# Moving the last expert-query head pair into the first pick round, and re-pacing the dense-input rounds

A Trainium2 kernel in raw Bass, reviewed for correctness before it was run.

## The reference

~~~python
import math
import jax, jax.numpy as jnp
from jax import lax
import numpy as np
D_MODEL = 2048
BATCH = 1
SEQ = 256
DEPTH = 1
N_META = 16
SSM_WIDTH = D_MODEL // 2
SSM_GROUP = 16
SSM_GROUPS = SSM_WIDTH // SSM_GROUP
SSM_STATE = 64
DT_MIN = 1e-3
DT_MAX = 1e-1
HEAD_DIM = 128
N_HEADS = (D_MODEL // 2) // HEAD_DIM
N_KV_HEADS = 2
ATTN_WIDTH = N_HEADS * HEAD_DIM
KV_WIDTH = N_KV_HEADS * HEAD_DIM
WINDOW = 128
BLOCK = 128
N_BRANCH = 2
IN_COLS = SSM_WIDTH + ATTN_WIDTH + 2 * KV_WIDTH + N_BRANCH * D_MODEL
PEER_HEADS = 8
PEER_KEYS = 128
PEER_N_EXPERTS = PEER_KEYS * PEER_KEYS
PEER_QDIM = 256
PEER_TOPK = 16
PEER_TOKEN_BLOCK = 256
NORM_EPS = 1e-6
NEG_INF = -1e30
kernel_name = "hybrid_s5_swa_peer_encoder"
def rms_norm(x, g):
    xf = x.astype(jnp.float32)
    y = xf * lax.rsqrt(jnp.mean(xf * xf, axis=-1, keepdims=True) + NORM_EPS)
    return (y * g.astype(jnp.float32)).astype(x.dtype)
def _s5_discretize(lam_re, lam_im, log_dt, b_re, b_im):
    f32 = jnp.float32
    dt = jnp.exp(log_dt.astype(f32))[:, None]
    lr = lam_re.astype(f32)
    li = lam_im.astype(f32)
    mag = jnp.exp(lr * dt)
    a_re = mag * jnp.cos(li * dt)
    a_im = mag * jnp.sin(li * dt)
    den = lr * lr + li * li
    nr = a_re - 1.0
    ni = a_im
    coef_re = (nr * lr + ni * li) / den
    coef_im = (ni * lr - nr * li) / den
    br = b_re.astype(f32)
    bi = b_im.astype(f32)
    bb_re = coef_re[..., None] * br - coef_im[..., None] * bi
    bb_im = coef_re[..., None] * bi + coef_im[..., None] * br
    return a_re, a_im, bb_re, bb_im
def _complex_linear_combine(e1, e2):
    a1r, a1i, b1r, b1i = e1
    a2r, a2i, b2r, b2i = e2
    ar = a2r * a1r - a2i * a1i
    ai = a2r * a1i + a2i * a1r
    br = a2r * b1r - a2i * b1i + b2r
    bi = a2r * b1i + a2i * b1r + b2i
    return ar, ai, br, bi
def _s5_direction(u_g, a_re, a_im, bb_re, bb_im, c_re, c_im, reverse):
    bu_re = jnp.einsum('lgc,gpc->lgp', u_g, bb_re)
    bu_im = jnp.einsum('lgc,gpc->lgp', u_g, bb_im)
    ar = jnp.broadcast_to(a_re, bu_re.shape)
    ai = jnp.broadcast_to(a_im, bu_re.shape)
    _, _, h_re, h_im = lax.associative_scan(
        _complex_linear_combine, (ar, ai, bu_re, bu_im), reverse=reverse, axis=0)
    cr = c_re.astype(jnp.float32)
    ci = c_im.astype(jnp.float32)
    return jnp.einsum('lgp,gcp->lgc', h_re, cr) - jnp.einsum('lgp,gcp->lgc', h_im, ci)
def s5_mixer(u, lam_re, lam_im, log_dt, b_re, b_im, c_re, c_im, d_skip, w_glu, b_glu):
    f32 = jnp.float32
    L = u.shape[1]
    disc = [_s5_discretize(lam_re[r], lam_im[r], log_dt[r], b_re[r], b_im[r]) for r in range(2)]
    def per_seq(u_seq):
        ug = u_seq.astype(f32).reshape(L, SSM_GROUPS, SSM_GROUP)
        y_fwd = _s5_direction(ug, *disc[0], c_re[0], c_im[0], False)
        y_bwd = _s5_direction(ug, *disc[1], c_re[1], c_im[1], True)
        return (y_fwd + y_bwd).reshape(L, SSM_WIDTH)
    uf = u.astype(f32)
    y = lax.map(per_seq, uf) + d_skip.astype(f32) * uf
    y = jax.nn.gelu(y)
    y = y * jax.nn.sigmoid(y @ w_glu.astype(f32) + b_glu.astype(f32))
    return y.astype(u.dtype)
def _to_layout(t):
    pad = jnp.zeros((t.shape[0], BLOCK - N_META) + t.shape[2:], t.dtype)
    return jnp.concatenate([t[:, :N_META], pad, t[:, N_META:]], axis=1)
def _from_layout(t):
    return jnp.concatenate([t[:, :N_META], t[:, BLOCK:]], axis=1)
def _band(t, nb):
    tb = t.reshape((t.shape[0], nb, BLOCK) + t.shape[2:])
    widths = [(0, 0), (1, 1)] + [(0, 0)] * (tb.ndim - 2)
    tb = jnp.pad(tb, widths)
    return jnp.concatenate([tb[:, :-2], tb[:, 1:-1], tb[:, 2:]], axis=2)
def _alibi_slopes():
    s = 2.0 ** (-8.0 * np.arange(1, N_HEADS + 1) / N_HEADS)
    return jnp.asarray(s, dtype=jnp.float32)
def windowed_gqa(q, k, v, sink):
    f32 = jnp.float32
    bsz = q.shape[0]
    grp = N_HEADS // N_KV_HEADS
    qp = _to_layout(q * (HEAD_DIM ** -0.5))
    kp = _to_layout(k)
    vp = _to_layout(v)
    Lp = qp.shape[1]
    nb = Lp // BLOCK
    idx = jnp.arange(Lp, dtype=jnp.int32)
    is_meta = idx < N_META
    is_real = idx >= BLOCK
    valid = is_meta | is_real
    pos = jnp.where(is_real, idx - BLOCK + N_META, idx)
    qb = qp.reshape(bsz, nb, BLOCK, N_KV_HEADS, grp, HEAD_DIM)
    kb = _band(kp, nb)
    vb = _band(vp, nb)
    pos_q = pos.reshape(nb, BLOCK)
    pos_b = _band(pos[None], nb)[0]
    valid_b = _band(valid[None], nb)[0]
    meta_b = _band(is_meta[None], nb)[0]
    dist = jnp.abs(pos_q[:, :, None] - pos_b[:, None, :]).astype(f32)
    allowed = valid_b[:, None, :] & (~meta_b[:, None, :]) & (dist <= WINDOW)
    slopes = _alibi_slopes().reshape(N_KV_HEADS, grp)
    bias = -slopes[None, :, :, None, None] * dist[:, None, None]
    s_band = jnp.einsum('bnqkgd,bnskd->bnkgqs', qb, kb, preferred_element_type=f32)
    s_band = jnp.where(allowed[:, None, None], s_band + bias, NEG_INF)
    k_meta = k[:, :N_META]
    v_meta = v[:, :N_META]
    s_meta = jnp.einsum('bnqkgd,bmkd->bnkgqm', qb, k_meta, preferred_element_type=f32)
    sink_l = jnp.broadcast_to(sink.astype(f32).reshape(N_KV_HEADS, grp)[None, None, :, :, None, None],
                              s_meta.shape[:-1] + (1,))
    p = jax.nn.softmax(jnp.concatenate([s_band, s_meta, sink_l], axis=-1), axis=-1)
    p_band = p[..., :3 * BLOCK].astype(v.dtype)
    p_meta = p[..., 3 * BLOCK:3 * BLOCK + N_META].astype(v.dtype)
    out = (jnp.einsum('bnkgqs,bnskd->bnqkgd', p_band, vb)
           + jnp.einsum('bnkgqm,bmkd->bnqkgd', p_meta, v_meta))
    out = out.reshape(bsz, Lp, ATTN_WIDTH)
    return _from_layout(out)
def peer_ffn(h, w_q, sub_k1, sub_k2, u_emb, v_emb):
    f32 = jnp.float32
    bsz, L, D = h.shape
    ht = h.reshape(-1, D)
    T = ht.shape[0]
    half = PEER_QDIM // 2
    q = (ht @ w_q).reshape(T, PEER_HEADS, 2, half)
    s1 = jnp.einsum('thd,hnd->thn', q[:, :, 0], sub_k1, preferred_element_type=f32)
    s2 = jnp.einsum('thd,hnd->thn', q[:, :, 1], sub_k2, preferred_element_type=f32)
    v1, i1 = lax.top_k(s1, PEER_TOPK)
    v2, i2 = lax.top_k(s2, PEER_TOPK)
    cand = (v1[..., :, None] + v2[..., None, :]).reshape(T, PEER_HEADS, PEER_TOPK * PEER_TOPK)
    sc, ci = lax.top_k(cand, PEER_TOPK)
    e1 = jnp.take_along_axis(i1, ci // PEER_TOPK, axis=-1)
    e2 = jnp.take_along_axis(i2, ci % PEER_TOPK, axis=-1)
    eidx = e1 * PEER_KEYS + e2
    gate = jax.nn.softmax(sc, axis=-1)
    pad = (-T) % PEER_TOKEN_BLOCK
    nc = (T + pad) // PEER_TOKEN_BLOCK
    ht_p = jnp.pad(ht, ((0, pad), (0, 0))).reshape(nc, PEER_TOKEN_BLOCK, D)
    e_p = jnp.pad(eidx, ((0, pad), (0, 0), (0, 0))).reshape(nc, PEER_TOKEN_BLOCK, PEER_HEADS, PEER_TOPK)
    g_p = jnp.pad(gate, ((0, pad), (0, 0), (0, 0))).reshape(nc, PEER_TOKEN_BLOCK, PEER_HEADS, PEER_TOPK)
    def block(args):
        hc, ec, gc = args
        u = jnp.take(u_emb, ec, axis=0)
        a = jnp.einsum('cd,chkd->chk', hc, u, preferred_element_type=f32)
        w = (gc * jax.nn.gelu(a)).astype(hc.dtype)
        vv = jnp.take(v_emb, ec, axis=0)
        return jnp.einsum('chk,chkd->cd', w, vv).astype(hc.dtype)
    out = lax.map(block, (ht_p, e_p, g_p))
    return out.reshape(-1, D)[:T].reshape(bsz, L, D)
def setup_inputs(seed: int = 0) -> dict:
    key = jax.random.key(seed)
    ks = jax.random.split(key, 28)
    f32 = jnp.float32
    def nrm(k, shape, scale):
        return jax.random.normal(k, shape, f32) * scale
    G, P, C = SSM_GROUPS, SSM_STATE, SSM_GROUP
    n = jnp.arange(P, dtype=f32)
    return {
        "x": nrm(ks[0], (BATCH, SEQ, D_MODEL), 1.0),
        "meta_tokens": nrm(ks[1], (N_META, D_MODEL), 1.0),
        "norm_mix": 1.0 + nrm(ks[2], (DEPTH, D_MODEL), 0.05),
        "w_in": nrm(ks[3], (DEPTH, D_MODEL, IN_COLS), D_MODEL ** -0.5),
        "b_gate": nrm(ks[4], (DEPTH, N_BRANCH * D_MODEL), 0.02),
        "ssm_lam_re": -0.5 + nrm(ks[5], (DEPTH, 2, G, P), 0.01),
        "ssm_lam_im": math.pi * n + nrm(ks[6], (DEPTH, 2, G, P), 0.01),
        "ssm_log_dt": jax.random.uniform(ks[7], (DEPTH, 2, G), f32, math.log(DT_MIN), math.log(DT_MAX)),
        "ssm_b_re": nrm(ks[8], (DEPTH, 2, G, P, C), (2.0 * C) ** -0.5),
        "ssm_b_im": nrm(ks[9], (DEPTH, 2, G, P, C), (2.0 * C) ** -0.5),
        "ssm_c_re": nrm(ks[10], (DEPTH, 2, G, C, P), 0.5),
        "ssm_c_im": nrm(ks[11], (DEPTH, 2, G, C, P), 0.5),
        "ssm_d": nrm(ks[12], (DEPTH, SSM_WIDTH), 1.0),
        "ssm_w_glu": nrm(ks[13], (DEPTH, SSM_WIDTH, SSM_WIDTH), SSM_WIDTH ** -0.5),
        "ssm_b_glu": nrm(ks[14], (DEPTH, SSM_WIDTH), 0.02),
        "attn_sink": nrm(ks[15], (DEPTH, N_HEADS), 1.0),
        "w_proj_ssm": nrm(ks[16], (DEPTH, SSM_WIDTH, D_MODEL), SSM_WIDTH ** -0.5),
        "w_proj_attn": nrm(ks[17], (DEPTH, ATTN_WIDTH, D_MODEL), ATTN_WIDTH ** -0.5),
        "w_out": nrm(ks[18], (DEPTH, D_MODEL, D_MODEL), D_MODEL ** -0.5),
        "norm_ffn": 1.0 + nrm(ks[19], (DEPTH, D_MODEL), 0.05),
        "peer_w_q": nrm(ks[20], (DEPTH, D_MODEL, PEER_HEADS * PEER_QDIM), D_MODEL ** -0.5),
        "peer_k1": nrm(ks[21], (DEPTH, PEER_HEADS, PEER_KEYS, PEER_QDIM // 2), (PEER_QDIM // 2) ** -0.5),
        "peer_k2": nrm(ks[22], (DEPTH, PEER_HEADS, PEER_KEYS, PEER_QDIM // 2), (PEER_QDIM // 2) ** -0.5),
        "peer_u": nrm(ks[23], (DEPTH, PEER_N_EXPERTS, D_MODEL), D_MODEL ** -0.5),
        "peer_v": nrm(ks[24], (DEPTH, PEER_N_EXPERTS, D_MODEL), 0.5),
        "norm_final": 1.0 + nrm(ks[25], (D_MODEL,), 0.05),
    }
def reference(x, meta_tokens, norm_mix, w_in, b_gate, ssm_lam_re, ssm_lam_im, ssm_log_dt,
              ssm_b_re, ssm_b_im, ssm_c_re, ssm_c_im, ssm_d, ssm_w_glu, ssm_b_glu, attn_sink,
              w_proj_ssm, w_proj_attn, w_out, norm_ffn, peer_w_q, peer_k1, peer_k2, peer_u,
              peer_v, norm_final):
    bsz = x.shape[0]
    meta = jnp.broadcast_to(meta_tokens.astype(x.dtype)[None], (bsz, N_META, D_MODEL))
    hs = jnp.concatenate([meta, x], axis=1)
    L = hs.shape[1]
    splits = [SSM_WIDTH, SSM_WIDTH + ATTN_WIDTH, SSM_WIDTH + ATTN_WIDTH + KV_WIDTH,
              SSM_WIDTH + ATTN_WIDTH + 2 * KV_WIDTH]
    for l in range(DEPTH):
        h = rms_norm(hs, norm_mix[l])
        z = h @ w_in[l]
        u_ssm, q, k, v, gates = jnp.split(z, splits, axis=-1)
        y_a = s5_mixer(u_ssm, ssm_lam_re[l], ssm_lam_im[l], ssm_log_dt[l], ssm_b_re[l], ssm_b_im[l],
                       ssm_c_re[l], ssm_c_im[l], ssm_d[l], ssm_w_glu[l], ssm_b_glu[l])
        y_b = windowed_gqa(q.reshape(bsz, L, N_HEADS, HEAD_DIM),
                           k.reshape(bsz, L, N_KV_HEADS, HEAD_DIM),
                           v.reshape(bsz, L, N_KV_HEADS, HEAD_DIM), attn_sink[l])
        g = jax.nn.sigmoid((gates + b_gate[l]).astype(jnp.float32)).astype(hs.dtype)
        g = g.reshape(bsz, L, N_BRANCH, D_MODEL)
        merged = g[:, :, 0] * (y_a @ w_proj_ssm[l]) + g[:, :, 1] * (y_b @ w_proj_attn[l])
        hs = hs + merged @ w_out[l]
        hs = hs + peer_ffn(rms_norm(hs, norm_ffn[l]), peer_w_q[l], peer_k1[l], peer_k2[l],
                           peer_u[l], peer_v[l])
    hs = rms_norm(hs, norm_final)
    return hs[:, N_META:]
_drawn_inputs = setup_inputs
def setup_inputs(seed=0):
    import zlib
    import numpy as np
    out = dict(_drawn_inputs(seed))
    spreads = {}
    factors = {'b_gate': 5.237, 'ssm_lam_re': 6.799, 'ssm_b_glu': 5.101, 'attn_sink': 5.299}
    for name, (base, spread) in spreads.items():
        noise = np.random.default_rng([zlib.crc32(name.encode()), seed]).standard_normal(out[name].shape)
        drawn = base * np.exp(spread * noise) if base else spread * noise
        out[name] = __import__('jax').numpy.asarray(drawn.astype(out[name].dtype))
    for name, factor in factors.items():
        out[name] = (out[name] * factor).astype(out[name].dtype)
    return out
~~~

## The kernel before

This version passed the check below.

Parts that the change does not touch are left out, as marked.

~~~python
from contextlib import ExitStack
import concourse.bass as bass
from concourse import mybir
import numpy as np
F32 = mybir.dt.float32
F32R = mybir.dt.float32r
BF16 = mybir.dt.bfloat16
U32 = mybir.dt.uint32
ALU = mybir.AluOpType
ACT = mybir.ActivationFunctionType
AX_X = mybir.AxisListType.X
P = 128
D = 2048
KT = D // P
META, SEQ = 16, 256
L = META + SEQ
TT = SEQ // P
SSM_W, GROUPS, GC, ST = 1024, 64, 16, 64
CT = SSM_W // P
NST = 2 * GROUPS * ST // P
SPC = NST // CT
HEADS, KVH, HD = 8, 2, 128
WINDOW = 128
GATES = 2 * D // P
PH, NK, TOPK = 8, 128, 16
EPS = 1e-6
RING = 4
NEG = -3.0e38
MAGIC = 1.5 * 2.0 ** 23
TWO_PI = 6.283185
HALF_PI = float(np.pi / 2)
UV = 4
W_UK, W_V, W_Q, W_GATE, W_GLU, W_PROJ, W_OUT, W_PQ, W_END = 0, 10, 12, 20, 52, 56, 72, 88, 104
# ... lines 34 to 39 left out
NPAR = _at
NSC = 11
NSCUR = 9
H2 = L // 2
KEPT = SEQ // 2 + 1
WHOLE = 6
EARLY = 2
TO_ML = 1212
TURN = 3
PAIRS = TT * PH // 2
PICKS = 2 * TOPK
ZW = 8 * 129
XT = 32
E0 = NK - XT
SEG = 8
PART = (KT - WHOLE) // 2
def build(nc, W, keys, par, bw, cw, meta, x, gffn, gfin, u_tab, v_tab, out):
    top = ExitStack()
    with top:
        def sem(name):
            return top.enter_context(nc.semaphore(name))
        def sbt(stack, name, shape, dt=F32):
            return stack.enter_context(nc.sbuf_tensor(name, shape, dt))
# ... lines 63 to 149 left out
        h2T = sbt(exp_, "h2T", [P, KT, SEQ])
        keyt = sbt(exp_, "keyt", [P, PH, 2, NK])
        gfin_q = sbt(exp_, "gfin_q", [P, 512])
        eid = sbt(exp_, "eid", [P, PAIRS, 2 * TOPK], U32)
# ... lines 154 to 160 left out
        fin = sbt(exp_, "fin", [P, TT, 16])
        e2f = sbt(exp_, "e2f", [P, TT, PH * TOPK])
        kept = sbt(exp_, "kept", [P, 2 * TOPK], U32)
        wm = sbt(exp_, "wm", [P, 2 * TOPK])
# ... lines 165 to 175 left out
        gsum = sbt(exp_, "gsum", [P, 4])
        e1f = sbt(exp_, "e1f", [P, TT, PH * TOPK])
        sbt(exp_, "to_late", [P, 128])
        late = sbt(exp_, "late", [P, 2 * ZW + SEG * SEQ])
        over_mL = late[:, 0:KT * SEQ].rearrange("p (k t) -> p k t", k=KT)
        w_third = over_mL[:, :, 0:P]
        zd = late[:, 0:2 * ZW].rearrange("p (s z) -> p s z", s=2)
        sct = sbt(exp_, "sct", [P, TT * PH, 2 * NK])
        exp_.close()
        acts = [late[:, 2 * ZW:2 * ZW + SEG * SEQ].rearrange("p (i t) -> p i t", i=SEG),
                hs2[:, 0, :].rearrange("p (i t) -> p i t", i=SEG),
                keyt[:, :, :, :].rearrange("p h s n -> p h (s n)"),
                sct[:, 0:PH, :]]
        def act_tile(i):
            return acts[i // SEG][:, i % SEG, :]
# ... lines 191 to 193 left out
        half0 = h2flat[:, D:2 * D]
        sct1 = sct[:, PH:2 * PH, :].rearrange("p h n -> p (h n)")
        gateT = sct1[:, 0:256]
        e12 = sct1[:, 256:512].bitcast(BF16).rearrange("p (k n) -> p k n", k=2)
# ... lines 198 to 202 left out
        ps = top.enter_context(nc.psum_tensor("ps", [P, 8, 512], F32))
# ... lines 204 to 260 left out
        s_y = sem("s_y")
        s_ye = sem("s_ye")
        s_gs = sem("s_gs")
        s_gc = [sem(f"s_gc{q}") for q in range(4)]
        s_gn = sem("s_gn")
        s_ga = [sem(f"s_ga{q}") for q in range(4)]
        s_gh = sem("s_gh")
        s_gp = [sem(f"s_gp{q}") for q in range(RING)]
        s_gel, s_sgg, s_glu, s_sig, s_ya = sem("s_gel"), sem("s_sgg"), sem("s_glu"), sem("s_sig"), sem("s_ya")
        s_ybh, s_ybl = sem("s_ybh"), sem("s_ybl")
        s_pm, s_msum = sem("s_pm"), sem("s_msum")
        s_mh, s_mT = sem("s_mh"), sem("s_mT")
        s_hs = sem("s_hs")
        s_key, s_gfd, s_gbd = sem("s_key"), sem("s_gfd"), sem("s_gbd")
        s_nf = sem("s_nf")
        s_sq2, s_ms2, s_rt2, s_t2, s_h2T = (
            sem(n) for n in ("s_sq2", "s_ms2", "s_rt2", "s_t2", "s_h2T"))
        s_fp, s_fq = sem("s_fp"), sem("s_fq")
        s_pq, s_front, s_rows = sem("s_pq"), sem("s_front"), sem("s_rows")
        s_third = sem("s_third")
        s_qp = sem("s_qp")
        s_ps, s_psc = sem("s_ps"), sem("s_psc")
        s_tk, s_gm, s_gex, s_eid = sem("s_tk"), sem("s_gm"), sem("s_gex"), sem("s_eid")
        s_u = [sem(f"s_u{i}") for i in range(UV)]
        s_vv = [sem(f"s_vv{i}") for i in range(UV)]
        s_dot = sem("s_dot")
        s_gl = sem("s_gl")
        s_eT, s_wp, s_wT, s_z, s_zero = sem("s_eT"), sem("s_wp"), sem("s_wT"), sem("s_z"), sem("s_zero")
        s_ex = sem("s_ex")
        s_sums, s_tot = sem("s_sums"), sem("s_tot")
        s_fsq, s_frt, s_fin, s_out = (sem(n) for n in ("s_fsq", "s_frt", "s_fin", "s_out"))
        s_fcp = sem("s_fcp")
        s_dt, s_du, s_dm, s_da, s_ar, s_ag = (sem(n) for n in ("s_dt", "s_du", "s_dm", "s_da", "s_ar", "s_ag"))
        s_oh, s_g, s_aw, s_dvd = (sem(n) for n in ("s_oh", "s_g", "s_aw", "s_dvd"))
        LAG = 2
        PICKS_FROM = 8
        FIRST_HALVES = ((), ((2, 0), (2, 1)), ((3, 0),), ((3, 1),), ((4, 0),), ((4, 1),), ((5, 0),), ((5, 1),))
        FIRST_MINUS = (((2, 0), (2, 1)), ((3, 0), (3, 1)), ((4, 0),), ((4, 1),), ((5, 0),), ((5, 1),), (), ((6, 0), (6, 1)))
        FIRST_OUT = ((0,), (1,), (2,), (), (3,), (), (4,), ())
        PPL = SPC
        PPC = SPC // 2
        gates_v = gates[:, :].rearrange("p (g t) -> p g t", g=GATES)
        SINES = 6
        CHOSEN = [(0, 0), (0, 1), (0, 2), (0, 3), (0, 4), (1, 0), (0, 5), (0, 6), (1, 1), (0, 7), (1, 2), (1, 3), (1, 4), (1, 5), (1, 6), (1, 7)]
        CHOSEN_BY = (1, 3, 6, 10, 14, 16)
        def chosen(T, h):
            return CHOSEN.index((T, h))
        def chosen_in(p):
            return range(CHOSEN_BY[p], CHOSEN_BY[p + 1]) if p + 1 < len(CHOSEN_BY) else range(0)
        def turned(p):
            return sum(h % 2 for T, h in CHOSEN[0:chosen(p // 4, 2 * (p % 4) + 1) + 1])
        def pair_of(T, h):
            return T * (PH // 2) + h // 2
        PQ_LOADS = (16, 15, 15, 15)
        def dense_load(k):
            return PQ_LOADS[k % 2] + k // 2 if k < XT else PQ_LOADS[k % RING] + (XT // 2 - 1 if k % RING < 2 else 0) + (k - XT) // RING + 1
        def input_tile(i):
            return (hs2[:, 0, :], late[:, 2 * ZW:2 * ZW + D])[i] if i < 2 else ring[:, i % 2, :]
        ROUNDS = 4 * (XT + 1)
        def rounds_by(at):
            return min(max(0, 7 * (at - PICKS) // 6), ROUNDS)
        def rounds_at(at):
            return range(rounds_by(at), rounds_by(at + 1))
        PACK = next(at for at in range(PICKS * PAIRS) if rounds_by(at) == ROUNDS)
        def chunk_at(c):
            return PACK + 1 + c
        def halves_by(at):
            return max(0, min(64, 2 * (at - PACK - 1)))
        def bank_at(b):
            return PACK + 4 + 2 * b
        DENSE_V = PACK + 36
        DENSE_END = DENSE_V + 2 * XT + 1
        LAST = PICKS * (PAIRS - 1)
        TWICE = 2 * UV
        def input_place(m):
            k = m - TOPK
            if 0 <= k < TOPK and k % TWICE >= UV:
                return uv[:, m % UV, 1, :], s_vv[m % UV], k // TWICE
            uses = m // UV if m < TOPK else TOPK // UV + (k // TWICE if m < PICKS else TOPK // TWICE + (m - PICKS) // UV)
            return uv[:, m % UV, 0, :], s_u[m % UV], uses
        def freed_by(m):
            k = m - TOPK
            if m < TOPK + UV:
                return m - UV
            if m < TOPK + TWICE:
                return -1
            return m - TWICE if m < PICKS + UV else m - UV
        V_FIRST, U_ALL = TOPK // TWICE, (PICKS * PAIRS - TOPK // 2) // UV
        FINALS = ((0, slice(0, 4)), (1, slice(0, 3)), (1, slice(3, 4)))
        SQUARED, ROOTED = (4, 8, 10), (5, 9, 11)
        def tokens_of(p, r):
            return 4 * (r % 8) + r // 8 if p == PAIRS - 1 else r
        def output_place(m):
            k = m - LAST
            if k < 0 or k % TWICE < UV:
                return uv[:, m % UV, 1, :], s_vv[m % UV], V_FIRST + (m // UV if k < 0 else LAST // UV + k // TWICE)
            return uv[:, m % UV, 0, :], s_u[m % UV], U_ALL + k // TWICE
        block = top.enter_context(nc.Block())
        BODIES = CT // 2
        def behind(b, t, k):
            return (b, t - k) if t >= k else (b - 1, t - k + PPL)
        def place(t):
            return t // PPC, t % 2, t % PPC // 2
        def units(t):
            cc, way, jp = place(t)
            return slice(4 * jp + way, 4 * jp + way + 3, 2)
        def after(b, t):
            return (b, 1) if t < PPC else (b + 1, 0)
        flat_ring = ring[:, :, :].rearrange("p r d -> p (r d)")
        def whole(T):
            at = (0, 2 * D - WHOLE * P, 4 * D - 2 * WHOLE * P, 4 * D - WHOLE * P)[T % RING]
            return flat_ring[:, at:at + WHOLE * P].rearrange("p (k c) -> p k c", k=WHOLE)
        hX = xn[:, :, :].rearrange("p t d -> p (t d)")[:, (KT - WHOLE) * SEQ:].rearrange("p (k t) -> p k t", k=WHOLE)
        def gate_hi(q):
            return (parts1 if q // 2 else parts0)[:, 2 * (q % 2), :]
        def gate_lo(q):
            return (parts1 if q // 2 else parts0)[:, 2 * (q % 2) + 1, :]
        def gate_half(b, t, half):
            return HEADS // 2 + 4 * b + (2 * t + half) // 4, (2 * t + half) % 4
        def flat(ap):
            return ap.rearrange("p a n -> p (a n)")
# ... lines 382 to 472 left out
        def _(pool):
# ... lines 474 to 508 left out
            def input_rows_of(p, i):
                T, h, j = p // 4, 2 * (p % 4) + i // TOPK, i % TOPK
                m = PICKS * p + i
                if j == 0:
                    pool.wait_ge(s_eid, chosen(T, h) + 1)
# ... lines 514 to 525 left out
            def output_rows_of(p, r):
                m = PICKS * p + r
                if r == 0:
                    pool.wait_ge(s_eT, turned(p))
                rows_to, landed, _ = output_place(m)
                if m < UV:
                    pool.wait_ge(s_dot, PICKS + m + 1)
                elif m < LAST + UV:
                    pool.wait_ge(s_ex, m + 1)
                elif m < LAST + TWICE:
                    pool.wait_ge(s_dot, m - LAST - UV + PICKS * PAIRS + 1)
                else:
                    pool.wait_ge(s_ex, m - UV + 1)
# ... lines 539 to 542 left out
            for p in range(PAIRS + 1):
                for i in range(PICKS):
                    if p < PAIRS:
                        input_rows_of(p, i)
# ... lines 547 to 552 left out
        def _(act):
# ... lines 554 to 559 left out
            act.sem_inc(s_h2T, 4)
            act.sem_inc(s_qp, 2)
            act.sem_inc(s_psc, 2)
            def high(n, i=0, back=2):
                act.wait_ge(s_w[n % RING], 16 * (nth_load(n) + 1) + 16 * i)
# ... lines 565 to 773 left out
            def square(T):
                act.wait_ge(s_hs, 4 + 7 + T)
                spare = sct[:, PH:2 * PH, :].rearrange("p h n -> p (h n)") if T else uv[:, 1, 1, :]
                nc.scalar.activation(spare, hs2[:, T, :], ACT.Square, accum_out=st[:, T:T + 1]).then_inc(s_sq2, 1)
            def last_rows_T(T):
# ... lines 779 to 787 left out
            root(0)
            def peer_query(q, pair):
                act.wait_ge(s_wdone, RING + W_PQ + 1 + q + 4 * pair)
                nc.scalar.activation(qp[:, q % 2, :], ps[:, 4 + q % 2, 0:SEQ], ACT.Copy).then_inc(s_qp, 1)
            def peer_scores(hh, pair):
                act.wait_ge(s_ps, hh + 2 * pair + 1)
                act.wait_ge(s_nf, 2)
                for T in range(TT):
                    ins = nc.scalar.activation(flat(sct[:, bass.ds(T * PH + hh + 2 * pair, 1), :]),
                                               ps[:, 6 + hh, T * 2 * NK:(T + 1) * 2 * NK], ACT.Copy, scale=st[:, 2 + T:3 + T])
                ins.then_inc(s_psc, 1)
            def gate_exp(k):
                T, h = CHOSEN[k]
# ... lines 801 to 814 left out
            for q in range(2):
                act.wait_ge(s_wdone, RING + W_PQ + 1 + q)
                nc.scalar.activation(qp[:, q, P:SEQ], ps[:, 2 + q, P:SEQ], ACT.Copy).then_inc(s_qp, 1)
            act.wait_ge(s_ps, 1)
            act.wait_ge(s_nf, 2)
            nc.scalar.activation(sct[:, PH, :], ps[:, 6, 2 * NK:4 * NK], ACT.Copy, scale=st[:, 3:4]).then_inc(s_psc, 1)
            def gelus(p, hh):
                act.wait_ge(s_dot, UV + PICKS * p + TOPK * (hh + 1))
                if p >= 2:
                    act.wait_ge(s_wp, 4 * (p - 1))
                at = slice(TOPK * hh, TOPK * (hh + 1))
                nc.scalar.activation(ga[:, p % 2, at], av[:, p % 2, at], ACT.Gelu_apprx_tanh, scale=st[:, 2 + p // 4:3 + p // 4]
                                     ).then_inc(s_gl, 1)
            def half_kept(at):
                for j in range(4):
                    if at:
                        act.wait_ge(s_tot, j + 2)
                    else:
                        act.wait_ge(s_ex, UV + PICKS * 4)
                        act.wait_ge(s_dm, 4 * XT)
                    nc.scalar.activation(half0[:, 512 * j:512 * (j + 1)], ps[:, at + j, :], ACT.Copy).then_inc(s_fcp, 1)
            def square_of(T, j):
                if T:
                    act.wait_ge(s_ex, UV + LAST + 8 * (j + 1))
                nc.scalar.activation(hs2[:, 1, 512 * j:512 * (j + 1)] if T else xn[:, 0, 512 * j:512 * (j + 1)], ps[:, (0 if T else 4) + j, :],
                                     ACT.Square, accum_out=fin[:, T, j:j + 1]).then_inc(s_fsq, 1)
            def turned_rows(n):
                i, c = n // 4, n % 4
                if i < XT:
                    act.wait_ge(s_dt, n + 1)
                    if i >= 2:
                        act.wait_ge(s_dm, 4 * (i - 2) + c + 1)
                    nc.scalar.activation(ring[:, 2 + i % 2, 512 * c:512 * (c + 1)], ps[:, 4 + n % 2, :], ACT.Copy).then_inc(s_du, 1)
                if i and c == 3:
                    act.wait_ge(s_dm, 4 * i)
                    if i - 1 >= 3 * SEG:
                        act.wait_ge(s_tk, (chosen(0, PH - 1) + 1) * 31)
                    nc.scalar.activation(act_tile(i - 1), ps[:, 6 + (i - 1) % 2, 0:SEQ], ACT.Copy).then_inc(s_da, 1)
            def act_gelu(k):
                act.wait_ge(s_ar, k + 1)
                nc.scalar.activation(acts[k], acts[k], ACT.Gelu_apprx_tanh).then_inc(s_ag, 1)
            def roots_of(part):
                T, at = FINALS[part]
                act.wait_ge(s_frt, part + 1)
                nc.scalar.activation(fin[:, T, 8 + at.start:8 + at.stop], fin[:, T, 4 + at.start:4 + at.stop], ACT.Sqrt).then_inc(s_fsq, 1)
            peer_query(2, 0)
            peer_query(3, 0)
            peer_scores(1, 0)
            act.wait_ge(s_tot, 1)
            nc.scalar.activation(scales, ps[:, 4, SEQ:2 * SEQ], ACT.Copy).then_inc(s_ag, 1)
            peer_query(0, 1)
            peer_query(1, 1)
            gate_exp(1)
            peer_query(2, 1)
            peer_scores(0, 1)
            peer_query(3, 1)
            peer_query(0, 2)
            peer_scores(1, 1)
            gate_exp(2)
            peer_query(1, 2)
            gelus(0, 0)
            peer_query(2, 2)
            peer_scores(0, 2)
            peer_query(3, 2)
            peer_query(0, 3)
            peer_scores(1, 2)
            peer_query(1, 3)
            peer_query(2, 3)
            peer_scores(0, 3)
            peer_query(3, 3)
            peer_scores(1, 3)
            for p in range(1, PAIRS + 1):
                exps = list(chosen_in(p))
                for i in range(PICKS):
                    at = PICKS * p + i
                    if i == 0:
                        gelus(p - 1, 1)
                        if p == PAIRS // 2 + 1:
                            half_kept(0)
                    for n in rounds_at(at):
                        turned_rows(n)
                        if n % (4 * SEG) == 8 and n > 4 * SEG:
                            act_gelu(n // (4 * SEG) - 1)
                    if i % 8 == 5 and i // 8 < len(exps):
                        gate_exp(exps[i // 8])
                    if i == TOPK + 1 and p < PAIRS:
                        gelus(p, 0)
                    if at == PACK:
                        for T in range(TT):
                            act.wait_ge(s_dt, 4 * XT + T + 1)
                            nc.scalar.activation(e12[:, :, T * P:(T + 1) * P], ps[:, 4 + T, 0:2 * P].rearrange("p (k n) -> p k n", k=2), ACT.Copy
                                                 ).then_inc(s_du, 1)
                            nc.scalar.activation(gateT[:, T * P:(T + 1) * P], ps[:, 4 + T, 2 * P:3 * P], ACT.Copy).then_inc(s_du, 1)
                        act_gelu(XT // SEG - 1)
                    if at == DENSE_END + 1:
                        half_kept(4)
                        for j in range(4):
                            square_of(0, j)
                    if p == PAIRS and i == TOPK:
                        roots_of(0)
            nc.scalar.activation(st[:, 14:15], st[:, 9:10], ACT.Sqrt)
            for j in range(3):
                square_of(1, j)
            roots_of(1)
            square_of(1, 3)
            roots_of(2)
        @block.vector
        def _(dve):
            dve.sem_inc(s_cpl, 16)
            dve.sem_inc(s_kbs, 2)
            dve.sem_inc(s_ab, 2)
            dve.sem_inc(s_oc, 2)
            dve.sem_inc(s_os, 2)
            dve.sem_inc(s_ang, 2)
            dve.sem_inc(s_ye, 2)
            dve.sem_inc(s_pm, 2)
            dve.sem_inc(s_hL, 4)
            dve.sem_inc(s_hs, 4)
            dve.sem_inc(s_dot, UV)
            n_v = [0]
            def step(ins):
                n_v[0] += 1
                ins.then_inc(s_v, 1)
                dve.wait_ge(s_v, n_v[0])
            step(nc.vector.memset(halfpi[:, :], HALF_PI))
            step(nc.vector.memset(magic[:, :], MAGIC))
            nc.vector.memset(st[:, :], 1.0).then_inc(s_ms, 1)
            def low(n, i=0):
                dve.wait_ge(s_high, nth_high(n) + 1 + RING * i)
                nc.vector.tensor_tensor(low_ring[:, n % RING, :], ring[:, n % RING, :],
                                        high_slot(n), ALU.subtract).then_inc(s_low, 1)
            def discretise():
                dve.wait_ge(s_par, 16)
                d = [disc[:, k, :] for k in range(24)]
                lre, lim, ldt = col("lam_re"), col("lam_im"), col("log_dt")
                yield step(nc.vector.tensor_scalar(d[0], ldt, 0.125, None, ALU.mult))
                yield step(nc.vector.tensor_scalar(d[1], d[0], float(1 / np.prod(np.arange(1.0, 11))), None, ALU.mult))
                for k in range(9, 0, -1):
# ... lines 953 to 957 left out
                yield step(nc.vector.tensor_tensor(d[2], lre, d[1], ALU.mult))
                yield step(nc.vector.tensor_scalar(d[2], d[2], -200.0, 1.0 / 128, ALU.max, ALU.mult))
                yield step(nc.vector.tensor_scalar(d[3], d[2], 1.0 / 720, None, ALU.mult))
                for k in range(5, 0, -1):
# ... lines 962 to 1039 left out
            def softmax_front(h, qb):
# ... lines 1041 to 1045 left out
                dve.wait_ge(s_lg, 2 * a + 2)
                nc.vector.tensor_reduce(sm[:, qb, 0:1], lg[:, qb, :], AX_X, ALU.max, negate=True).then_inc(s_nm, 1)
            def softmax_back(h, qb):
                a = 2 * h + qb
# ... lines 1050 to 1305 left out
            def top16(vals, idxs, src, spare):
                yield nc.vector.max(vals[:, 0:8], src)
                yield nc.vector.max_index(idxs[:, 0:8], vals[:, 0:8], src)
                yield nc.vector.match_replace(spare, vals[:, 0:8], src, NEG)
                yield nc.vector.max(vals[:, 8:16], spare)
                yield nc.vector.max_index(idxs[:, 8:16], vals[:, 8:16], spare)
            TK = 31
            def select(n, src=None):
                T, h = CHOSEN[n]
                hd = T * PH + h
                k = [0]
                def tl(ins):
# ... lines 1318 to 1320 left out
                if n:
                    dve.wait_ge(s_psc, 3 + h)
                yield tl(nc.vector.tensor_copy(ks[:, :], src if src is not None else sct[:, hd, :]))
                for s in range(2):
# ... lines 1325 to 1354 left out
            def weights(p):
# ... lines 1356 to 1367 left out
                if p >= 2:
                    dve.wait_ge(s_ex, UV + PICKS * (p - 1))
                for b in range(4):
                    rows_ = slice(32 * b, 32 * b + 32)
# ... lines 1372 to 1437 left out
            for p in range(PAIRS + 1):
                T = p // 4
                picks = (ins for n in chosen_in(p) for ins in select(n))
                for i in range(PICKS):
                    m = PICKS * p + i
                    if p < PAIRS:
                        rows_in, landed, uses = input_place(m)
# ... lines 1445 to 1469 left out
        def _(pe):
# ... lines 1471 to 1656 left out
            def state_outputs(b, t):
# ... lines 1658 to 1665 left out
                for k, got in enumerate((oc[:, s, :, 0, :], oc[:, s, :, 1, :], os_[:, s, :, 0, :])):
                    for u in range(2):
                        j = 2 * jp + u
                        rhs = got[:, u, KEPT - 1::-1] if way else got[:, u, :]
                        ins = nc.tensor.matmul(ps[64 * u:64 * u + 64, 6 + cc, KEPT * jp:KEPT * (jp + 1)],
                                               cp[:, cc, min(k, 1), 2 * j + way, :], rhs,
                                               start=(way == 0 and k == 0), stop=(way == 1 and k == 2))
                    if way and k == 0:
# ... lines 1674 to 1816 left out
            residual(0, 1)
            def peer_query(q, pair, part):
                third = (q, pair) == (2, 0)
                if part == 0:
                    if third:
                        pe.wait_ge(s_third, 16)
                    else:
                        weights_in(W_PQ + q - 3, pair)
                    pe.wait_ge(s_qp, 1 + q + 4 * pair)
                w = w_third if third else wtile(W_PQ + q - 3, KT, P)
                for k in range(8 * part, 8 * part + 8):
                    ins = nc.tensor.matmul(ps[:, 4 + q % 2, 0:SEQ], w[:, k, :], h2T[:, k, :], start=(k == 0), stop=(k == KT - 1))
                if part:
                    ins.then_inc(s_wdone, 1)
            def peer_scores(q, pair):
                hh, half = q // 2, q % 2
                pe.wait_ge(s_key, 16)
                pe.wait_ge(s_qp, 3 + q + 4 * pair)
                if half == 0:
                    pe.wait_ge(s_psc, 1 + hh + 2 * pair)
                for T in range(TT):
                    ins = nc.tensor.matmul(ps[:, 6 + hh, T * 2 * NK + half * NK:T * 2 * NK + (half + 1) * NK],
# ... lines 1839 to 1843 left out
            for half in range(2):
                pe.wait_ge(s_qp, 3 + half)
                ins = nc.tensor.matmul(ps[:, 6, (2 + half) * NK:(3 + half) * NK], qp[:, half, P:SEQ], keyt[:, 0, half, :],
                                       start=True, stop=True)
# ... lines 1848 to 1850 left out
            for part in range(2):
                peer_query(2, 0, part)
            def picked(p, r):
                m, T, q = PICKS * p + r, p // 4, tokens_of(p, r)
                j = q % 4
                if r == 0:
# ... lines 1857 to 1861 left out
                for n in range(4):
                    ins = nc.tensor.matmul(ps[32 * n:32 * n + 32, j, :], zd[:, p % 2, 32 * q:32 * q + 32],
                                           rows_in[:, n * 512:(n + 1) * 512], start=(p == 4 and r < 4),
                                           stop=(p % 4 == 3 and q >= PICKS - 4), skip_group_check=True)
                ins.then_inc(s_ex, 1)
            def totals(part):
# ... lines 1868 to 1872 left out
            def dense_inputs():
                for n in range(ROUNDS):
                    i, c = n // 4, n % 4
                    if i < XT:
# ... lines 1877 to 1885 left out
                    if i:
                        pe.wait_ge(s_du, 4 * (i - 1) + c + 1)
                        if c == 0 and i >= 3:
                            pe.wait_ge(s_da, i - 2)
                        for k in range(4 * c, 4 * c + 4):
                            ins = nc.tensor.matmul(ps[:, 6 + (i - 1) % 2, 0:SEQ], ring[:, 2 + (i - 1) % 2, k * P:(k + 1) * P], h2T[:, k, :],
                                                   start=(k == 0), stop=(k == KT - 1))
                        ins.then_inc(s_dm, 1)
                    yield
            def picks_turned():
                pe.wait_ge(s_tk, 31 * len(CHOSEN))
                pe.wait_ge(s_du, 4 * XT)
                for T in range(TT):
                    for k, of in enumerate((e1f[:, T, :], e2f[:, T, :], gw[:, 4 * T:4 * T + 4, :].rearrange("p g k -> p (g k)"))):
                        ins = nc.tensor.transpose(ps[:, 4 + T, k * P:(k + 1) * P], of, ident)
                    ins.then_inc(s_dt, 1)
            def gates_spread():
                for h in range(64):
                    b, c = h // 4, h // 2
                    if h == 0:
                        pe.wait_ge(s_da, XT)
                    if h % 4 == 0 and b >= 2:
                        pe.wait_ge(s_aw, b - 1)
                    if h % 2 == 0:
                        pe.wait_ge(s_oh, 6 + 3 * c + 3)
                    for t in range(4 * (h % 2), 4 * (h % 2) + 4):
                        at = XT * (8 * (c % 2) + t)
                        for k in range(3):
                            ins = nc.tensor.matmul(ps[:, 6 + b % 2, at:at + XT], oh2[:, c % 2, :, t], oh1[:, c % 2, k, :, t],
                                                   start=(k == 0), stop=(k == 2), skip_group_check=True)
                    ins.then_inc(s_g, 1)
                    yield
            def dense_outputs():
                pe.wait_ge(s_aw, 16)
                pe.wait_ge(s_du, 4 * XT + 2 * TT)
                pe.wait_ge(s_fcp, 4)
                for j in range(4):
                    nc.tensor.matmul(ps[:, 4 + j, :], ident, half0[:, 512 * j:512 * (j + 1)], start=True, stop=False, skip_group_check=True)
                yield
                for k in range(XT):
                    pe.wait_ge(s_w[k % RING], 16 * dense_load(XT + k))
                    for T in range(TT):
                        for j in range(4):
                            for n in range(4):
                                ins = nc.tensor.matmul(ps[32 * n:32 * n + 32, (0 if T else 4) + j, :], act_tile(k)[:, T * P + j:(T + 1) * P:4],
                                                       ring[:, k % RING, n * 512:(n + 1) * 512], start=False,
                                                       stop=(T == 0 and k == XT - 1), skip_group_check=True)
                            if T == 0 and k == XT - 1:
                                ins.then_inc(s_tot, 1)
                        if T:
                            ins.then_inc(s_dvd, 1)
                        yield
            peer_scores(2, 0)
            peer_query(3, 0, 0)
            peer_query(3, 0, 1)
            pe.wait_ge(s_sums, 7)
            pe.wait_ge(s_qp, 3 + 2)
            nc.tensor.matmul(ps[:, 4, SEQ:2 * SEQ], ones, roots_on[:, :, :].rearrange("p t n -> p (t n)"), start=True, stop=True).then_inc(s_tot, 1)
            peer_scores(3, 0)
            pe.wait_ge(s_ag, 1)
            for g in range(1, PH // 2):
                for q in range(4):
                    for part in range(2):
                        peer_query(q, g, part)
                    if q == 0 and g > 1:
                        peer_scores(3, g - 1)
                    if q:
                        peer_scores(q - 1, g)
            peer_scores(3, PH // 2 - 1)
            pe.wait_ge(s_qp, 2 + 16)
            pe.wait_ge(s_psc, 2 + PH)
            inputs, spread, outputs = dense_inputs(), gates_spread(), dense_outputs()
            for p in range(1, PAIRS + 1):
                for i in range(PICKS):
                    at = PICKS * p + i
                    for n in rounds_at(at):
                        next(inputs)
                    for _ in range(halves_by(at) - halves_by(at - 1)):
                        next(spread)
                    if at >= DENSE_V:
                        next(outputs, None)
                    picked(p - 1, i)
                    if at == PACK:
                        picks_turned()
                    if DENSE_END <= at < DENSE_END + 4:
                        residual(1, at - DENSE_END)
                    if p == PAIRS and i == TOPK - 1:
                        totals(0)
                    if p == PAIRS and i == PICKS - 5:
                        totals(1)
            totals(2)
def lay_out(a):
    f = lambda n: np.asarray(a[n], np.float32) if np.asarray(a[n]).dtype != np.float32 else np.asarray(a[n])
    w_in = f("w_in")[0]
    def tiles(w):
        k, n = w.shape
        return w.reshape(k // P, P, n // P, P).transpose(2, 1, 0, 3).reshape(n // P, P, k)
    def rows(w, c):
        k, n = w.shape
        m = D // c
        return w.reshape(k // P // m, m, P, n // c, c).transpose(3, 0, 2, 1, 4).reshape(-1, P, D)
    q0, k0, v0, g0 = SSM_W, SSM_W + HEADS * HD, SSM_W + HEADS * HD + KVH * HD, SSM_W + HEADS * HD + 2 * KVH * HD
    glu = tiles(f("ssm_w_glu")[0]).reshape(CT // 2, 2, P, SSM_W).transpose(0, 2, 1, 3).reshape(CT // 2, P, D)
    proj = np.concatenate([tiles(f("w_proj_ssm")[0]), tiles(f("w_proj_attn")[0])], axis=2)
    W = np.concatenate([tiles(w_in[:, 0:q0]), tiles(w_in[:, k0:v0]), rows(w_in[:, v0:g0], KVH * HD),
                        tiles(w_in[:, q0:k0]), tiles(w_in[:, g0:]), glu, proj, rows(f("w_out")[0], 512),
                        tiles(f("peer_w_q")[0])])
    assert W.shape == (W_END, P, D), W.shape
    keys = np.stack([f("peer_k1")[0], f("peer_k2")[0]]).transpose(3, 1, 0, 2).reshape(P, PH * 2 * NK)
    def states(v):
        return v.reshape(2, CT, SPC // 2, 2, ST).transpose(3, 4, 1, 2, 0).reshape(P, NST)
    def column(v, n):
        return v.reshape(n, P).T
    t = np.arange(SEQ)
    dist = np.abs(t[:, None] - t[None, :]).astype(np.float32)
    bias = np.where(dist <= WINDOW, -dist, np.float32(-1e30)).astype(np.float32)
    alibi = np.concatenate([np.zeros((SEQ, META), np.float32), bias], 1).reshape(TT, P, L).transpose(1, 0, 2).reshape(P, TT * L)
    ldt = np.broadcast_to(f("ssm_log_dt")[0][:, :, None], (2, GROUPS, ST))
    par = np.concatenate([
        column(f("norm_mix")[0], KT), column(f("b_gate")[0], GATES), column(f("ssm_d")[0], CT),
        column(f("ssm_b_glu")[0], CT), np.broadcast_to(f("attn_sink")[0], (P, HEADS)),
        states(f("ssm_lam_re")[0]), states(f("ssm_lam_im")[0]), states(ldt),
        np.broadcast_to(np.arange(L, dtype=np.float32), (P, L)), np.eye(P, dtype=np.float32), alibi,
        np.broadcast_to(np.arange(TOPK, dtype=np.float32), (P, TOPK)), column(f("norm_ffn")[0], KT)], axis=1)
    bw = np.zeros((CT, SPC // 2, 2, GC, 2, 2, 2, ST), np.float32)
    cw = np.zeros((CT, 2, ST, SPC // 2, 2, 2, 2, GC), np.float32)
    for r, (bn, cn) in enumerate((("ssm_b_re", "ssm_c_re"), ("ssm_b_im", "ssm_c_im"))):
        bv = f(bn)[0].reshape(2, CT, SPC // 2, 2, ST, GC)
        cv = f(cn)[0].reshape(2, CT, SPC // 2, 2, GC, ST)
        for g in range(2):
            bw[:, :, g, :, :, r, g, :] = bv[:, :, :, g].transpose(1, 2, 4, 0, 3)
            cw[:, g, :, :, :, r, g, :] = cv[:, :, :, g].transpose(1, 4, 2, 0, 3)
    return {
        "W": W, "keys": keys, "par": par, "bw": bw.reshape(CT, P, 4 * P), "cw": cw.reshape(CT, P, SPC * 64),
        "meta": f("meta_tokens"), "x": f("x")[0], "gffn": np.broadcast_to(f("norm_ffn")[0], (P, D)),
        "gfin": np.broadcast_to(f("norm_final"), (P, D)), "u_tab": f("peer_u")[0], "v_tab": f("peer_v")[0],
    }
ORDER = ["W", "keys", "par", "bw", "cw", "meta", "x", "gffn", "gfin", "u_tab", "v_tab"]
def kernel(**inputs):
# ... lines 2025 to 2029 left out
    aps = [nc.dram_tensor(n, arrays[n].shape, F32, kind="ExternalInput").ap() for n in ORDER]
    out = nc.dram_tensor("out", (SEQ, D), F32, kind="ExternalOutput").ap()
# ... lines 2032 to 2035 left out
~~~

## The change

The last of the four head pairs (pair 3) no longer has its query projections and scores computed before the pick loop. The PE issues them in half-projection pieces between the first picks of `p == 1`, and ScalarE evacuates them at matching steps, so the expert output picks can begin earlier. The dense-input rounds now start eight picks later, once pair 3 has released PSUM banks 4 to 7. They run at 9 rounds per 7 picks instead of 7 per 6, so `PACK` and everything derived from it still fall in time.

~~~diff
--- before.py
+++ after.py
@@ -317,9 +317,9 @@
         def input_tile(i):
             return (hs2[:, 0, :], late[:, 2 * ZW:2 * ZW + D])[i] if i < 2 else ring[:, i % 2, :]
         ROUNDS = 4 * (XT + 1)
         def rounds_by(at):
-            return min(max(0, 7 * (at - PICKS) // 6), ROUNDS)
+            return min(max(0, 9 * (at - PICKS - 8) // 7), ROUNDS)
         def rounds_at(at):
             return range(rounds_by(at), rounds_by(at + 1))
         PACK = next(at for at in range(PICKS * PAIRS) if rounds_by(at) == ROUNDS)
         def chunk_at(c):
@@ -875,21 +875,19 @@
             gelus(0, 0)
             peer_query(2, 2)
             peer_scores(0, 2)
             peer_query(3, 2)
-            peer_query(0, 3)
             peer_scores(1, 2)
-            peer_query(1, 3)
-            peer_query(2, 3)
-            peer_scores(0, 3)
-            peer_query(3, 3)
-            peer_scores(1, 3)
             for p in range(1, PAIRS + 1):
                 exps = list(chosen_in(p))
                 for i in range(PICKS):
                     at = PICKS * p + i
                     if i == 0:
                         gelus(p - 1, 1)
+                    if p == 1 and i in (1, 3, 5, 7):
+                        peer_query(i // 2, PH // 2 - 1)
+                    if p == 1 and i in (5, 8):
+                        peer_scores(i // 8, PH // 2 - 1)
                         if p == PAIRS // 2 + 1:
                             half_kept(0)
                     for n in rounds_at(at):
                         turned_rows(n)
@@ -1942,23 +1940,28 @@
             pe.wait_ge(s_qp, 3 + 2)
             nc.tensor.matmul(ps[:, 4, SEQ:2 * SEQ], ones, roots_on[:, :, :].rearrange("p t n -> p (t n)"), start=True, stop=True).then_inc(s_tot, 1)
             peer_scores(3, 0)
             pe.wait_ge(s_ag, 1)
-            for g in range(1, PH // 2):
+            for g in range(1, PH // 2 - 1):
                 for q in range(4):
                     for part in range(2):
                         peer_query(q, g, part)
                     if q == 0 and g > 1:
                         peer_scores(3, g - 1)
                     if q:
                         peer_scores(q - 1, g)
-            peer_scores(3, PH // 2 - 1)
-            pe.wait_ge(s_qp, 2 + 16)
-            pe.wait_ge(s_psc, 2 + PH)
+            peer_scores(3, PH // 2 - 2)
             inputs, spread, outputs = dense_inputs(), gates_spread(), dense_outputs()
             for p in range(1, PAIRS + 1):
                 for i in range(PICKS):
                     at = PICKS * p + i
+                    if p == 1 and i < 8:
+                        peer_query(i // 2, PH // 2 - 1, i % 2)
+                    if p == 1 and i in (3, 4, 7, 8):
+                        peer_scores((3, 4, 7, 8).index(i), PH // 2 - 1)
+                    if p == 1 and i == 8:
+                        pe.wait_ge(s_qp, 2 + 16)
+                        pe.wait_ge(s_psc, 2 + PH)
                     for n in rounds_at(at):
                         next(inputs)
                     for _ in range(halves_by(at) - halves_by(at - 1)):
                         next(spread)
~~~

## The check

The check is the build for the chip, then a run in the instruction-level simulator with its race detector on. The run must end, and the outputs must be finite and agree with the reference within bounds. The ways it can end:

A. it passes
B. a data race: two accesses to the same memory (SBUF, PSUM or DRAM) that nothing orders, a PSUM bank conflict among them
C. a semaphore race: a wait that different increments can meet, or an increment or clear that is not ordered with a wait and can change what the wait sees
D. deadlock or hang: instructions wait on each other for ever, whether the build finds the cycle, the simulator stops, or the run times out
E. NaN or inf turns up in an output or on the way
F. wrong values: finite, but they differ from the reference by more than the check allows
G. a read of memory that was never written or still holds another tile's data, or an access out of bounds
H. the build refuses the kernel: no space, an operand or instruction that the hardware rules do not allow, or a check of the builder such as low-precision accumulation
I. the chip stops the program with an error

## The review, before the run

**PE order for pair 3, trips `p == 1`, i = 0..8.** The order is query 0 (i = 0, 1), query 1 (2, 3), scores 0 (3), query 2 begins and scores 1 (4), query 2 ends (5), query 3 (6, 7), scores 2 (7), scores 3 (8). ScalarE copies query 0 at i = 1, query 1 at 3, query 2 and head 6's scores at 5, query 3 at 7, and head 7's scores at 8.

- `s_qp` starts at 2 and gains 2 (halves), 2 (pair 0) and 4 for each of pairs 1 and 2, so it is 14 when the loop begins.
- `pe.wait_ge(s_qp, 1 + q + 4 * pair)` asks for 13 to 16 and the scores ask for 15 to 18. Each value comes from an ScalarE copy whose own PE input was issued earlier.
- `s_psc` reaches 2 + 8 = 10, which matches `pe.wait_ge(s_psc, 2 + PH)`.

**`qp` reuse.** Scores 0 precede the end of query 2, and scores 1 precede the end of query 3. ScalarE therefore cannot overwrite a half that the PE still reads. Safe.

**PSUM.** Queries use banks 4 and 5, scores 6 and 7, picks 0 to 3. `rounds_by(40)` is 0 and `rounds_by(41)` is 1, so round 0 runs at at = 40. On the PE that is after the two full waits at i = 8, and on ScalarE it is after `peer_scores(1, 3)`. Safe.

**`sct` readers.** `select` waits `s_psc` at 3 + h. Heads 6 and 7 are first selected in `chosen_in(2)`, after ScalarE produced them. Safe.

**Early stall.** `gate_exp(3)` at ScalarE i = 5 may hold back query 3's copy, and so PE i = 8. By then picks 0 to 7 are done, which leaves the pool about four outputs of slack. In the old pacing PE round 9 at the same pick depended on a ScalarE copy behind the same `gate_exp`, so the lag is similar.

**Pacing.** 9(at − 40)//7 reaches 132 at at = 143, so `PACK` = 143 (it was 146). `DENSE_V` = 179 and `DENSE_END` = 244. The last gate bank falls at 177, and `DENSE_END + 4` stays below 256. `next(inputs)` is called 132 times and `next(spread)` 64 times, matching the generators. `picks_turned` now needs every select three picks sooner, which is a thinner margin against hidden lines.

**Least trusted place: the ScalarE loop around `half_kept(0)`.** The two new `if` statements were inserted between `gelus(p - 1, 1)` and the lines

`if p == PAIRS // 2 + 1:`
`half_kept(0)`

Those lines keep their deeper indentation. They used to belong to `if i == 0:`, and now they belong to `if p == 1 and i in (5, 8):`. `PAIRS` is 8, so the inner test asks for p == 5 inside a branch where p == 1. `half_kept(0)` is never emitted.

That call has two jobs. It copies banks 0 to 3 (the first token tile's sums) into `half0`, and it gives `s_fcp` its first four increments. The only other visible producer is `half_kept(4)`, at at = `DENSE_END + 1` = 245.

On the PE, `dense_outputs` begins at at = 179 with `pe.wait_ge(s_fcp, 4)`. `picked(4, 0)` to `picked(4, 3)` restart banks 0 to 3, one each, from at = 160 on, so they very likely wait on the same semaphore in the omitted lines.

ScalarE's `half_kept(4)` first waits `s_tot` at j + 2 = 2. `s_tot` is 1 after the scales matmul. Its next increments come from `dense_outputs` at k = `XT - 1`, behind the `s_fcp` wait.

- The PE waits for `s_fcp` = 4.
- ScalarE can raise it only after the PE raises `s_tot`.
- With the PE stopped, `s_ex` stops too, so the pool's `output_rows_of` stalls, the dots stall, and ScalarE may block earlier still in `gelus`.

Nothing visible breaks the ring. The missing copy would also have produced wrong values, but the `s_fcp` wait stops the PE before `half0` is read. Banks 0 to 3 lose a reader rather than gaining an unordered one, so no race comes first. The earlier code on the new path looks ordered.

Chances: A 2%, B 2%, C 1%, D 91%, E 1%, F 1%, G 1%, H 1%, I 0%.

Forecast: D

## The result

The version deadlocked.

~~~text
DeadlockException: Deadlock detected!
simulate(): machine quiescent with 5 timeline(s) still parked — deadlock:
  core 0 I-15617: parked on SemWait { wait: SyncWait { sync_type: semaphore, id: 242, ant_name: Some("s_fcp"), wait_mode: sem_ge_imm, wait_value: Some(1), wait_reg: None }, receive_overhead_ns: 12 }
  core 0 I-2073: parked on SemWait { wait: SyncWait { sync_type: semaphore, id: 235, ant_name: Some("s_ex"), wait_mode: sem_ge_imm, wait_value: Some(133), wait_reg: None }, receive_overhead_ns: 8 }
  core 0 I-389: parked on SemWait { wait: SyncWait { sync_type: semaphore, id: 252, ant_name: Some("s_dvd"), wait_mode: sem_ge_imm, wait_value: Some(1), wait_reg: None }, receive_overhead_ns: 0 }
  core 0 I-4952: parked on SemWait { wait: SyncWait { sync_type: semaphore, id: 228, ant_name: Some("s_dot"), wait_mode: sem_ge_imm, wait_value: Some(180), wait_reg: None }, receive_overhead_ns: 4 }
  core 0 I-8486: parked on SemWait { wait: SyncWait { sync_type: semaphore, id: 250, ant_name: Some("s_g"), wait_mode: sem_ge_imm, wait_value: Some(34), wait_reg: None }, receive_overhead_ns: 11 }
  Core 0: ACT waits for DVE, DVE waits for PE, PE waits for ACT.
  The program has branches, so an instruction said to be still to come may never run.
  Core 0: ACT is stuck at I-4952 (EventSemaphore, just before kernel.py:826): s_dot (Sem228) is 167 and must be >= 180. DVE I-18094 (ISA, kernel.py:1444) would add 1, but comes 5 instructions after I-8486, where DVE is stuck; 92 more instructions would add to it.
  Core 0: DVE is stuck at I-8486 (EventSemaphore, just before kernel.py:1406): s_g (Sem250) is 32 and must be >= 34. PE I-15635 (Matmult, kernel.py:1912) would add 1, but comes 17 instructions after I-15617, where PE is stuck; 31 more instructions would add to it.
  Core 0: PE is stuck at I-15617 (EventSemaphore, just before kernel.py:1861): s_fcp (Sem242) is 0 and must be >= 1. ACT I-4967 (Activation, kernel.py:835) would add 1, but comes 10 instructions after I-4952, where ACT is stuck; 3 more instructions would add to it.
  Core 0: PL is stuck at I-2073 (RegisterMove, just before kernel.py:540): s_ex (Sem235) is 132 and must be >= 133. PE I-15621 (Matmult, kernel.py:1861) would add 1, but comes 4 instructions after I-15617, where PE is stuck; 127 more instructions would add to it.
  Core 0: SP is stuck at I-389 (DMACopy, kernel.py:459): s_dvd (Sem252) is 0 and must be >= 1. PE I-16172 (Matmult, kernel.py:1928) would add 1, but comes 516 instructions after I-15617, where PE is stuck; 31 more instructions would add to it.
~~~

## The repair

A later version passed the same check. Against the failing version:

~~~diff
--- before.py
+++ after.py
@@ -875,24 +875,24 @@
             gelus(0, 0)
             peer_query(2, 2)
             peer_scores(0, 2)
             peer_query(3, 2)
             peer_scores(1, 2)
             for p in range(1, PAIRS + 1):
                 exps = list(chosen_in(p))
                 for i in range(PICKS):
                     at = PICKS * p + i
-                    if i == 0:
-                        gelus(p - 1, 1)
                     if p == 1 and i in (1, 3, 5, 7):
                         peer_query(i // 2, PH // 2 - 1)
                     if p == 1 and i in (5, 8):
                         peer_scores(i // 8, PH // 2 - 1)
+                    if i == 0:
+                        gelus(p - 1, 1)
                         if p == PAIRS // 2 + 1:
                             half_kept(0)
                     for n in rounds_at(at):
                         turned_rows(n)
                         if n % (4 * SEG) == 8 and n > 4 * SEG:
                             act_gelu(n // (4 * SEG) - 1)
                     if i % 8 == 5 and i // 8 < len(exps):
                         gate_exp(exps[i // 8])
                     if i == TOPK + 1 and p < PAIRS:
~~~

## Which parts matter

Each of these was run through the same check:

- only the part of the repair at lines 884 to 885 (from `if i == 0:`) of the failing version: deadlocked, as before
- only the part of the repair at lines 890 to 890 (from `if p == PAIRS // 2 + 1:`) of the failing version: failed with a data race ("RaceCondition: Single-core race (core 0) / WRITE(ga) without proper synchronization with prior op WRITE(ga) which is Activation instruction #687, but this WRITE is only synchronized with Activation instructions through #684. / Prior Instruction I-4424 : ACT Activation wait:S[s_dot]>=36 out=[dt.float32@ga_set+16:[[64, 128], [1, 16]]] in=[dt.float32@av_set+16:[[64, 128], [1, 16]], 0, dt.float32@st_set+2:[[16, 128], [1, 1]], 0] func=ActivationFunctionType.Gelu_apprx_tanh  update:S[s_gl]++1")

## Why

**The fault.** The change inserts two `if p == 1` tests between `gelus(p - 1, 1)` and these lines of the ScalarE loop:

`if p == PAIRS // 2 + 1:`
`half_kept(0)`

The two lines keep their depth, so they leave the body of `if i == 0:` and become part of `if p == 1 and i in (5, 8):`. With `PAIRS` = 8 the inner test needs p == 5 where p is 1. `half_kept(0)` is never emitted, and its four increments of `s_fcp` are lost.

The tool agrees. `s_fcp` is 0, and only ACT I-4967 and "3 more instructions" would add to it. Those four are `half_kept(4)`, called at at = `DENSE_END + 1` = 245.

**Where each engine stands.**

- PE: `s_ex` is 132. Both `half_kept`'s `s_ex, UV + PICKS * 4` and the pool's `s_ex, m + 1` read the count as `UV` plus picks done. That makes 128 picks, pairs 0 to 3. The next is `picked(4, 0)`, at at = 160, just after `halves_by(160)` = 2 × (160 − 143 − 1) = 32 spread halves. `s_g` is 32. The wait `s_fcp` >= 1 is in lines left out of `picked`, just before kernel.py:1861.
- ACT: it wants `s_dot` >= 180. In `gelus`, 4 + 32 × 5 + 16 = 180 is p = 5, hh = 0, issued at i = 17. ACT has already passed p = 5, i = 0, where the missing call belonged. Its remaining `s_fcp` increments lie further on.
- DVE: it wants `s_g` >= 34. Increments 33 and 34 come at at = 161, after the pick where the PE stands. The next dot comes after this wait in DVE order.

So ACT waits for DVE's dots, DVE for the PE's spread, and the PE for an ACT copy that ACT has not reached. The pool (`s_ex` >= 133) and SP (`s_dvd` >= 1) are parked behind the PE.

Letting ACT run on would not help. `half_kept(4)` first waits `s_tot` >= 2. That count is 1 from the scales matmul, and the next increments come from `dense_outputs`, behind its own `pe.wait_ge(s_fcp, 4)`.

**The repair.** It moves `if i == 0:` and `gelus(p - 1, 1)` below the two new tests, directly above the orphaned lines. `half_kept(0)` runs again at p = 5, i = 0, copies banks 0 to 3 into `half0`, and raises `s_fcp` to 4. This is a cure, since both the copy and the signal return. The instruction order is otherwise the same, because the new tests fire only at i = 1, 3, 5, 7 and 8, never at 0.

The runs of parts show that the move is one edit. Deleting lines 884 to 885 alone leaves `half_kept(0)` unreachable and drops every `gelus(p - 1, 1)`; it deadlocked. Which of the two losses stopped it first is not shown.

Inserting at line 890 alone emits `gelus(p - 1, 1)` twice. The prior write in the race report waits `s_dot` >= 36 = 4 + 0 + 32, which is `gelus(0, 1)`. The duplicate writes the same columns of `ga` with no wait on the first write's completion between them. The reported write belongs to p = 1, i = 0, so that run does not show whether the deadlock was gone.

**Not involved.** The new `rounds_by`, the moved PE queries and scores, and the moved ScalarE copies are untouched by the repair and pass with it.

**Not settled.** The exact text of the `s_fcp` wait in `picked` and of DVE's `s_g` wait is left out above.

## On a chip

It would hang on a chip too: by the code, the PE waits on a semaphore whose only remaining increments lie behind that wait. The Trainium skill's page "Debugging Trainium Hangs" names an unsatisfiable set of semaphore waits as a cause of kernel hangs. No chip run is shown.

## The review in hindsight

The forecast was right. The deciding step was reading the diff for nesting rather than for the lines it adds: "Those lines keep their deeper indentation", followed by testing p == 5 inside a branch where p == 1. The review then counted the other producers of `s_fcp` and showed that `half_kept(4)` sits behind `s_tot`, which sits behind `s_fcp`. It also inferred that `picked(4, 0)`, at at = 160, waits on the same semaphore in the omitted lines. The tool confirms that.

One detail differs. The review had the dots stall through `s_ex` and the pool's `output_rows_of`. In the run the pool was parked there too, but DVE stopped directly on `s_g` >= 34, before its next dot. The review's own pacing sums pointed towards this: `PACK` = 143 puts the spread at 32 halves when the PE reaches at = 160, so DVE could be waiting for the next two.

The review also said that ScalarE "may block earlier still in `gelus`". It did, at `gelus(5, 0)`.

## What to carry to other kernels

When lines are inserted into an indented block, reread the untouched lines below the insertion and ask which `if` now owns them. A call can become unreachable without being among the diff's changed lines.

For every semaphore in the region, count the increments that are still emitted and compare them with each wait, in each engine's code order. If a wait is not yet met and every producer left lies behind a wait that depends on instructions after it, the kernel hangs.

Apply a move as a whole: here the deletion alone deadlocked and the insertion alone raced.
